# A change to a kernel

A Trainium2 kernel in raw Bass. Each change is traced through the code before it is run; then its result is given, and at the end why.

## The inputs

From the reference program:

~~~python
D_MODEL = 1024
BATCH = 1
SEQ = 256
DEPTH = 2
CHUNK = 64
D_MIX = D_MODEL
D_LRU = D_MIX // 2
LRU_BLOCKS = 8
LRU_BLOCK = D_LRU // LRU_BLOCKS
CONV_WIDTH = 4
LRU_C = 8.0
D_ATTN = D_MIX - D_LRU
HEAD_DIM = 64
N_Q_HEADS = D_ATTN // HEAD_DIM
N_KV_HEADS = 2
Q_PER_KV = N_Q_HEADS // N_KV_HEADS
D_KV = N_KV_HEADS * HEAD_DIM
WINDOW = 128
WINDOW_CHUNKS = WINDOW // CHUNK
BAND = WINDOW_CHUNKS * CHUNK
ROT_DIM = HEAD_DIM // 4
ROPE_THETA = 500000.0
MASK_VALUE = -1e30
OFF_GATE = D_LRU
OFF_Q = 2 * D_LRU
OFF_K = OFF_Q + D_ATTN
OFF_V = OFF_K + D_KV
D_IN = OFF_V + D_KV
D_FF = 2816
N_EXPERTS = 8
TOP_K = 2
D_FF_EXPERT = 2816
MOE_BLOCK = 256
N_DENSE = (DEPTH + 1) // 2
N_MOE = DEPTH // 2
DEEPNORM_ALPHA = (2 * DEPTH) ** 0.25
DEEPNORM_BETA = (8 * DEPTH) ** -0.25
LN_EPS = 1e-5
kernel_name = 'hybrid_rglru_swa_moe_deepnorm'
F32 = jnp.float32
~~~

The reference program's inputs, by name, type and shape:

~~~text
x: float32 [1, 256, 1024]
ln1_g: float32 [2, 1024]
ln1_b: float32 [2, 1024]
w_in: float32 [2, 1024, 1792]
conv_w: float32 [2, 4, 512]
conv_b: float32 [2, 512]
lru_wa: float32 [2, 8, 64, 64]
lru_ba: float32 [2, 512]
lru_wx: float32 [2, 8, 64, 64]
lru_bx: float32 [2, 512]
lru_lambda: float32 [2, 512]
attn_sink: float32 [2, 8]
w_out: float32 [2, 1024, 1024]
ln2_g: float32 [2, 1024]
ln2_b: float32 [2, 1024]
ffn_w_gate: float32 [1, 1024, 2816]
ffn_w_up: float32 [1, 1024, 2816]
ffn_w_down: float32 [1, 2816, 1024]
router_w: float32 [1, 1024, 8]
router_b: float32 [1, 8]
exp_w_gate: float32 [1, 8, 1024, 2816]
exp_w_up: float32 [1, 8, 1024, 2816]
exp_w_down: float32 [1, 8, 2816, 1024]
~~~

## The kernel

This version passes the check below. Parts that the changes do not touch are left out, as marked.

~~~python
from contextlib import ExitStack
import numpy as np
import concourse.bass as bass
from concourse import mybir
F32 = mybir.dt.float32
F32R = mybir.dt.float32r
I32 = mybir.dt.int32
U32 = mybir.dt.uint32
ALU = mybir.AluOpType
ACT = mybir.ActivationFunctionType
AX = mybir.AxisListType.X
P = 128
T = 256
NT = T // P
D = 1024
KT = D // P
DEPTH = 2
DLRU = 512
CT = DLRU // P
TAPS = 4
HD = 64
NH = 8
NKV = 2
CH = 64
ROT = 16
F = 2816
FC = 256
NCH = F // FC
NE = 8
ALPHA = float((2 * DEPTH) ** 0.25)
EPS = 1e-5
BIG = 1.0e6
PW = 2048
RING = 11
SPLIT = 3
HW = PW // 2
MIXP = 11
FFP = 3 * NCH
STREAM = 2 * MIXP + FFP
NPIECE = STREAM + NE * FFP
FFORDER = [("A", 0), ("B", 0)]
# ... lines 42 to 44 left out
STEP = {kc: i for i, kc in enumerate(FFORDER)}
H_AT = {STEP[("B", c)] + 1: c for c in range(NCH)}
T_AFTER = {(STEP[("A", 1)] if c == 0 else STEP[("D", c - 1)]): c for c in range(NCH - 1)}
HT_AT = {i + 1: c for i, c in T_AFTER.items()}
T_MID = STEP[("D", NCH - 2)]
SCAT_AFTER = {3: 0, 9: 1}
ACC_AT = {4: (0, 0), 7: (0, 1), 10: (1, 0), 13: (1, 1)}
ST_AFTER = 10
ST_AT = 11
S_AT = 14
GATHER_AFTER = {17: 0, 20: 1}
XG_AT = FFP - 1
WIDE = 128
NARROW = 64
CLASSES = "WNWNWNWN"
NJ = len(CLASSES)
EXTRA = 8
FIRST = NE - 1
FIRST_S_AT = 22
FIRST_GATHER_AFTER = {25: 0, 28: 1}
NTAB = NJ + EXTRA + 1
def piece_of(m):
    J, i = divmod(m, FFP)
    return CLASSES[J], J // 2, i
WARM = {"start": 8, "mixer": 2, "dense": 12, "last_mixer": 18, "tile": 20, "split": 9, "rank": 10, "slots": 5}
POOL_PIECES = (MIXP + 1, MIXP + FFP + 1)
CHANW = TAPS * CT + 4 * CT
PARW = CHANW + 2 * NH
class Steps:
    def __init__(self, eng, sem):
        self.eng, self.sem, self.base, self.k = eng, sem, 0, 0
    def link(self, ins):
        self.mark(ins)
        self.settle()
    def mark(self, ins):
        self.k += 1
        ins.then_inc(self.sem, 1)
    def settle(self):
        self.eng.wait_ge(self.sem, self.base + self.k)
def build(nc, W, x_d, par_d, wbd_d, gb_d, cst_d, rt_d, out_d):
    with ExitStack() as ctx:
        def sb(name, shape, dt=F32):
            return ctx.enter_context(nc.sbuf_tensor(name, shape, dt))
        def sem(name):
            return ctx.enter_context(nc.semaphore(name))
# ... lines 90 to 93 left out
        with nc.sbuf_tensor("ah", [P, KT * T], F32R) as ah:
# ... lines 95 to 97 left out
        hT = sb("hT", [P, 2, 2 * P])
        al = sb("al", [P, KT * T], F32R)
        hth = sb("hth", [P, NT, FC], F32R)
        htl = sb("htl", [P, NT, FC], F32R)
        ident = sb("ident", [P, P])
        par = sb("par", [P, DEPTH, PARW])
        cs = sb("cs", [P, NT, 2, ROT])
        nsp = sb("nsp", [P, 5, DEPTH, CT])
        sm = sb("sm", [P, 4, 16])
        bnst = sb("bnst", [P, NT, 2, 6])
        mv = sb("mv", [P, NT, 2])
        rstd = sb("rstd", [P, NT])
        eps = sb("eps", [P, 1])
        extra_i = sb("extra_i", [P, 1], I32)
        jobs_i = sb("jobs_i", [P, NTAB], I32)
        junk = sb("junk", [P, 9])
        with nc.sbuf_tensor("scr", [P, 10384], F32) as scr:
            pass
        rtab = sb("rtab", [P, 3 * P + KT * NE + NE])
        msc = sb("msc", [P, 272])
        S = sb("S", [P, NT, P], F32R)
        ST = sb("ST", [P, NT, P], F32R)
        he = sb("he", [P, FC])
        yh = sb("yh", [P, D], F32R)
        yl = sb("yl", [P, D], F32R)
# ... lines 123 to 128 left out
        xgl = al[:, 0:KT * P].rearrange("p (k s) -> p k s", k=KT)
        def region(first, n, pat=None, **kw):
            r = scr[:, first:first + n]
            return r.rearrange(pat, **kw) if pat else r
        wbd = region(0, 1024, pat="p (g c n) -> p g c n", g=2, c=CT)
        avec = region(0, 1024, pat="p (c t) -> p c t", c=CT)
        up = region(1024, 1040, pat="p (c t) -> p c t", c=CT)
        tmp = region(1024, 1024, pat="p (c t) -> p c t", c=CT)
        uc = region(2064, 1024, pat="p (c t) -> p c t", c=CT)
        ri = region(3088, 2048, pat="p (g c t) -> p g c t", g=2, c=CT)
        pt = region(3088, 2048, pat="p (b r q) -> p b r q", b=4, r=4)
        gel = region(5136, 1024, pat="p (c t) -> p c t", c=CT)
        qkv = region(6160, 1536, pat="p (t n) -> p t n", t=NT)
        kd = region(7696, 512, pat="p (t g n) -> p t g n", t=NT, g=NKV)
        pr = region(6160, 2048, pat="p (b r k) -> p b r k", b=4, r=4)
        sq = region(3088, D)
        z = region(8208, D)
        gb = region(6160, 2048, pat="p (a n) -> p a n", a=2)
        qT = region(8208, 1024, pat="p (r t) -> p r t", r=4)
        ropa = region(8208, 320, pat="p (t h n) -> p t h n", t=NT, h=10)
        ropb = region(8528, 320, pat="p (t h n) -> p t h n", t=NT, h=10)
        kT = region(9232, 640, pat="p (g t) -> p g t", g=NKV)
        vo = region(9872, 256, pat="p (t n) -> p t n", t=NT)
        ve = region(10128, 256, pat="p (t n) -> p t n", t=NT)
        hs = region(0, NT * FC, pat="p (t n) -> p t n", t=NT)
        tri = rtab[:, 0:P]
        ones = rtab[:, P:2 * P]
        iota = rtab[:, 2 * P:3 * P]
        rw = rtab[:, 3 * P:3 * P + KT * NE]
        rb = rtab[:, 3 * P + KT * NE:]
        rw2 = hth[:, 0, 0:KT * 2 * NE].rearrange("p (k a e) -> p k a e", k=KT, a=2)
        def small(first, n, pat=None, **kw):
            r = msc[:, first:first + n]
            return r.rearrange(pat, **kw) if pat else r
        lgs = he
        lg = small(0, 16, "p (t e) -> p t e", t=NT)
# ... lines 165 to 178 left out
        def tab(first, n=NE):
            return tabs[:, first:first + n]
        def grid(first):
            return tabs[:, first:first + NTAB * NE].rearrange("p (j e) -> p j e", j=NTAB)
# ... lines 183 to 192 left out
        bank = ctx.enter_context(nc.psum_tensor("bank", [P, 8, 512], F32))
# ... lines 194 to 222 left out
        v_rdy = sem("v_rdy")
        sq_rdy = sem("sq_rdy")
        ylru_rdy = sem("ylru_rdy")
        yh_rdy = sem("yh_rdy")
        yl_rdy = sem("yl_rdy")
        s_ps = sem("s_ps")
        s_max = sem("s_max")
        s_exp = sem("s_exp")
        es_rdy = sem("es_rdy")
        y_ps = sem("y_ps")
        mean_rdy = sem("mean_rdy")
        ss_rdy = sem("ss_rdy")
        eps_rdy = sem("eps_rdy")
        rw_h = sem("rw_h")
        rw_l = sem("rw_l")
        yh_sb = sem("yh_sb")
        xn_h = sem("xn_h")
        xn_l = sem("xn_l")
        acc0_rdy = sem("acc0_rdy")
        p_rdy = sem("p_rdy")
        pt_ps = sem("pt_ps")
        pt_sb = sem("pt_sb")
        o_ps = sem("o_ps")
        acc_done = sem("acc_done")
        wc_rdy = sem("wc_rdy")
# ... lines 248 to 285 left out
        dve_step = sem("dve_step")
# ... lines 287 to 290 left out
        SB = (0, 1, 7, 6)
        LB = (7, 1, 0, 6)
        def xbank(t, g):
            return 6 * t + g
# ... lines 295 to 344 left out
        def _(pool):
# ... lines 346 to 348 left out
            def low(p):
                for h in range(2):
                    pool.wait_ge(hi_rdy, 2 * p + h + 1)
                    nc.gpsimd.tensor_tensor(wlo[:, p % SPLIT, h * HW:(h + 1) * HW], raw[:, p % RING, h * HW:(h + 1) * HW],
                                            whi[:, p % SPLIT, h * HW:(h + 1) * HW].bitcast(F32),
                                            ALU.subtract).then_inc(pool_lo, 1)
            def job_tables():
# ... lines 356 to 358 left out
                G = nc.gpsimd
                ids = iota[:, 0:NE]
                def by_e(a):
                    return a.unsqueeze(2).broadcast_to([P, NE, NE])
                def by_f(a):
                    return a.unsqueeze(1).broadcast_to([P, NE, NE])
                def rows(a):
                    return a.unsqueeze(1).broadcast_to([P, NTAB, NE])
                def cols(a):
                    return a.unsqueeze(2).broadcast_to([P, NTAB, NE])
                def total(dst, src, via):
                    link(G.tensor_tensor(via[:, :, 0:4], src[:, :, 0:4], src[:, :, 4:8], ALU.add))
                    link(G.tensor_tensor(via[:, :, 0:2], via[:, :, 0:2], via[:, :, 2:4], ALU.add))
                    link(G.tensor_tensor(dst.unsqueeze(2), via[:, :, 0:1], via[:, :, 1:2], ALU.add))
# ... lines 373 to 412 left out
                for t in range(NT):
# ... lines 414 to 416 left out
                    if t == NT - 1:
                        ins.then_inc(tab_rdy, 1)
                    else:
                        link(ins)
# ... lines 421 to 424 left out
                for t in range(NT):
# ... lines 426 to 428 left out
                    if t == NT - 1:
                        ins.then_inc(tab_rdy, 1)
                    else:
                        link(ins)
            for l in range(DEPTH):
# ... lines 434 to 439 left out
                pool.wait_ge(pt_ps, 4 * (l + 1))
                pool.dma_start(gb.rearrange("p a n -> p (a n)"), gb_d[2 * l]).then_inc(gb_in, 16)
                if l == 0:
                    low(POOL_PIECES[0])
                pool.wait_ge(x_rdy, 2 * NT * (2 * l + 1))
                if l == 0:
                    pool.dma_start(gb.rearrange("p a n -> p (a n)"), gb_d[1]).then_inc(gb_in, 16)
                    low(POOL_PIECES[1])
                else:
# ... lines 449 to 452 left out
                    for n in range(2):
                        pool.wait_ge(acc_done, 1)
                        pool.wait_ge(ysc_rdy, n + 1)
                        sl = acc[:, 1, n * 512:(n + 1) * 512]
                        nc.gpsimd.tensor_tensor(sl, sl, ysc[:, n * 512:(n + 1) * 512], ALU.add).then_inc(acc1_rdy, 1)
                    for n in range(2):
                        pool.wait_ge(xs_rdy, n + 1)
                        sl = acc[:, 0, n * 512:(n + 1) * 512]
                        nc.gpsimd.tensor_tensor(sl, sl, gbx[:, 1, n * 512:(n + 1) * 512], ALU.add).then_inc(xb_rdy, 1)
        @block.tensor
        def _(pe):
            def piece(p, h=1):
                if p in POOL_PIECES:
                    pe.wait_ge(pool_lo, 2 * POOL_PIECES.index(p) + h + 1)
                else:
                    pe.wait_ge(lo_rdy, 2 * p + h + 1)
            def transpose_x(ph, t):
                for g in range(2):
                    if ph == 0:
                        pe.wait_ge(x_in[t], 16)
                        pe.wait_ge(ident_in, 16)
                    else:
                        pe.wait_ge(x_rdy, 2 * (NT * (ph - 1) + t) + g + 1)
                    for k in range(4):
                        last = nc.tensor.transpose(bank[:, xbank(t, g), k * P:(k + 1) * P],
                                                   x[:, t, (4 * g + k) * P:(4 * g + k + 1) * P], ident[:])
                    last.then_inc(xT_ps, 1)
            def keep_warm(n, b, src=ah[:, 4 * T:4 * T + 512]):
                for _ in range(n):
                    nc.tensor.matmul(bank[:, b, :], src[:, 0:P], src, start=True, stop=True)
            def split_ready(ph, t, g):
                pe.wait_ge(xTl_rdy, 4 * ph + 2 * t + g + 1)
            def three(out, sh, sl, mh, ml, first, last):
                nc.tensor.matmul(out, sh, mh, start=first, stop=False, skip_group_check=True)
                nc.tensor.matmul(out, sh, ml, start=False, stop=False, skip_group_check=True)
                return nc.tensor.matmul(out, sl, mh, start=False, stop=last, skip_group_check=True)
            def mixer(l):
                p0 = l * (MIXP + FFP)
                def wslot(p):
                    s = p % SPLIT
                    return (whi[:, s, :].rearrange("p (k n) -> p k n", k=KT),
                            wlo[:, s, :].rearrange("p (k n) -> p k n", k=KT))
                def channels(p, b):
                    piece(p)
                    wh, wl = wslot(p)
                    for c in range(2):
                        for k in range(KT):
                            last = three(bank[:, b, c * T:(c + 1) * T], wh[:, k, c * P:(c + 1) * P],
                                         wl[:, k, c * P:(c + 1) * P], xTh[:, k, :], xTl[:, k, :], k == 0, k == KT - 1)
                            if c and k % 4 == 3:
                                last.then_inc(used, 1)
                def rows(p, b, t, first=False):
                    wh, wl = wslot(p)
                    for k in range(KT):
                        if k % 4 == 0:
                            if first:
                                split_ready(2 * l, t, k // 4)
                            piece(p, k // 4)
                        last = three(bank[:, b, t * 256:(t + 1) * 256], xTh[:, k, t * P:(t + 1) * P],
                                     xTl[:, k, t * P:(t + 1) * P], wh[:, k, :], wl[:, k, :], k == 0, k == KT - 1)
                        if t == NT - 1 and k % 4 == 3:
                            last.then_inc(used, 1)
                def gates(cp):
                    pe.wait_ge(wbd_in, 16 * (l + 1))
                    pe.wait_ge(uc_rdy, CT * l + 2 * cp + 2)
                    for g in range(2):
                        b = cp if g == 0 else 7 - cp
                        for c in range(2):
                            last = nc.tensor.matmul(bank[:, b, c * T:(c + 1) * T], wbd[:, g, 2 * cp + c, :],
                                                    uc[:, 2 * cp + c, :], start=True, stop=True)
                        last.then_inc(gate_ps, 1)
                if l == 0:
                    pe.wait_ge(warm_rdy, 1)
                    keep_warm(WARM["start"], 6)
                else:
                    keep_warm(WARM["dense"], 6)
                transpose_x(2 * l, 0)
                if l == 0:
                    transpose_x(0, 1)
                rows(p0, 2, 0, True)
                if l:
                    transpose_x(2 * l, 1)
                rows(p0, 2, 1, True)
                channels(p0 + 1, 0)
                channels(p0 + 2, 1)
                def heads(j):
                    return lambda t, k: (xTh[:, 2 * j + k, t * P:(t + 1) * P], xTl[:, 2 * j + k, t * P:(t + 1) * P])
                for t in range(NT):
# ... lines 541 to 608 left out
            def down_half(p, act_t, last_piece, t, n, frees, signals):
                for k in range(2):
                    piece(p, k)
                    sh, sl = act_t(t, k)
                    at = slice(k * HW + n * 512, k * HW + (n + 1) * 512)
                    last = three(bank[:, 2 + 2 * t + n, :], sh, sl, whi[:, p % SPLIT, at], wlo[:, p % SPLIT, at],
                                 False, last_piece and k == 1)
                    if frees:
                        last.then_inc(used, 1)
                if signals and not frees:
                    last.then_inc(y_ps, 1)
            def down(p, act_t, first, last_piece, t):
                for k in range(2):
                    piece(p, k)
                    last = downmm(p % SPLIT, k, act_t(t, k), first and k == 0, last_piece and k == 1, t)
                    if t == NT - 1:
                        last.then_inc(used, 1)
# ... lines 626 to 639 left out
            def gate_up(slot, half, k, th, tl, t, b):
                wh = whi[:, slot, k * 512:(k + 1) * 512]
                wl = wlo[:, slot, k * 512:(k + 1) * 512]
                kk = 4 * half + k
                return three(bank[:, b, :], th[:, kk, t * P:(t + 1) * P], tl[:, kk, t * P:(t + 1) * P],
                             wh, wl, kk == 0, kk == KT - 1)
            def transpose_h(src, nt):
                for t in range(nt):
                    for k in range(2):
                        last = nc.tensor.transpose(bank[:, 6 + t, k * P:(k + 1) * P], src(t, k), ident[:])
                last.then_inc(hT_ps, 1)
            def dense():
                def gate_up_tile(i, half, t):
                    for k in range(4):
                        if k % 2 == 0:
                            piece(MIXP + i, k // 2)
                        last = gate_up((MIXP + i) % SPLIT, half, k, xTh, xTl, t, t)
                        if i == 1 and t == 0:
                            if k == 1:
                                transpose_x(1, 1)
                            if k == 3:
                                last.then_inc(gu0_ps, 1)
                        if t == NT - 1 and k % 2:
                            last.then_inc(used, 1)
                def turn_h(c):
                    pe.wait_ge(h_rdy, NT * (c + 1))
                    if c:
                        pe.wait_ge(hTl_rdy, c)
                    transpose_h(lambda t, k: hs[:, t, k * P:(k + 1) * P], NT)
                keep_warm(WARM["mixer"], 6)
                for t in range(NT):
                    if t == 0:
                        transpose_x(1, t)
                    for half in range(2):
                        split_ready(1, t, half)
                        gate_up_tile(half, half, t)
                for i, (kind, c) in enumerate(FFORDER[:T_MID]):
                    if i < 2:
                        continue
                    for t in range(NT):
                        if kind == "D":
                            if t == 0:
# ... lines 682 to 693 left out
                def even(t, k):
                    return h0[:, t, k * P:(k + 1) * P], l0[:, t, k * P:(k + 1) * P]
                def odd(t, k):
                    return h1[:, t, k * P:(k + 1) * P], l1[:, t, k * P:(k + 1) * P]
# ... lines 698 to 710 left out
            def gather(b, m):
                for k in range(4):
                    kk = 4 * b + k
                    for n, (t, a) in enumerate(((0, xnh), (0, xnl), (1, xnh), (1, xnl))):
                        last = nc.tensor.matmul(bank[:, 4 + b, k * P:k * P + m], a[:, t, kk * P:(kk + 1) * P],
                                                S[:, t, 0:m], start=(n == 0), stop=(n == 3))
                last.then_inc(xg_ps, 1)
            def scatter(t, n, b, k):
                nc.tensor.matmul(bank[:, b, :], ST[0:k, t, :], yh[0:k, n * 512:(n + 1) * 512], start=True, stop=False)
                nc.tensor.matmul(bank[:, b, :], ST[0:k, t, :], yl[0:k, n * 512:(n + 1) * 512], start=False,
                                 stop=True).then_inc(sc_ps, 1)
# ... lines 722 to 740 left out
            def between(i, J, wide, wide_before, wide_after, first):
                if i in SCAT_AFTER and not first:
                    t = SCAT_AFTER[i]
                    if t == 0:
                        pe.wait_ge(yl_sb, J)
                        pe.wait_ge(st_sb, J)
                    else:
                        pe.wait_ge(acc_rdy, J * 4 - 2)
                    scatter(t, 0, 4, WIDE if wide_before else NARROW)
                    scatter(t, 1, 5, WIDE if wide_before else NARROW)
                if i == ST_AFTER:
                    n = WIDE if wide else NARROW
                    for t in range(NT):
                        last = nc.tensor.transpose(bank[0:n, 7, t * P:(t + 1) * P], S[:, t, 0:n].bitcast(F32), ident[:])
                    last.then_inc(st_ps, 1)
                halves = FIRST_GATHER_AFTER if first else GATHER_AFTER
                if i in halves:
                    if not first:
                        pe.wait_ge(acc_rdy, J * 4)
                    pe.wait_ge(S_rdy, J + 2)
                    gather(halves[i], WIDE if wide_after else NARROW)
            def wide_job(J, n, first):
                def turn_h(c):
                    pe.wait_ge(h_rdy, NT * NCH + J * NCH + c + 1)
                    transpose_h(lambda t, k: he[:, k * P:(k + 1) * P], 1)
# ... lines 766 to 791 left out
                def turn_h(c):
                    pe.wait_ge(h_rdy, J * NCH + (NT * NCH + c + 1))
                    for n in range(2):
                        last = nc.tensor.matmul(bank[n * NARROW:(n + 1) * NARROW, 6, 0:P],
                                                he[:, n * NARROW:(n + 1) * NARROW], ident[:], start=True, stop=True)
                    last.then_inc(hT_ps, 1)
# ... lines 798 to 804 left out
                            pe.wait_ge(hT_sb, n * NCH + (c + 1))
                        if kind != "D" and c == 0 and h == 0:
                            pe.wait_ge(xga_sb if kind == "A" else xgb_sb, n + 1)
                        last = narrow_piece(kind, c, slot, h)
                        if h:
                            last.then_inc(freed, 1)
                        if i == T_MID and h == 0:
                            turn_h(NCH - 1)
                    if i in T_AFTER:
                        turn_h(T_AFTER[i])
                    between(i, J, False, wide_before, wide_after, False)
            def router():
                keep_warm(WARM["last_mixer"], 6)
                transpose_x(3, 0)
                keep_warm(WARM["tile"], 6, htl[:, :, :].rearrange("p t n -> p (t n)"))
                transpose_x(3, 1)
                keep_warm(WARM["split"], 3, htl[:, :, :].rearrange("p t n -> p (t n)"))
                split_ready(3, 1, 1)
                pe.wait_ge(rw_l, 1)
                for k in range(KT):
                    nc.tensor.matmul(bank[0:2 * NE, 2, 0:T], rw2[:, k].rearrange("p a e -> p (a e)"), xTh[:, k, :],
                                     start=k == 0, stop=False, skip_group_check=True)
                    last = nc.tensor.matmul(bank[0:NE, 2, 0:T], rw2[:, k, 0, :], xTl[:, k, :], start=False,
                                            stop=k == KT - 1, skip_group_check=True)
                last.then_inc(lgT_ps, 1)
                pe.wait_ge(lgT_sb, 1)
                for t in range(NT):
                    nc.tensor.transpose(bank[:, 3, 3 * NE + 2 * t * NE:3 * NE + 2 * (t + 1) * NE],
                                        lgs[0:2 * NE, t * P:(t + 1) * P], ident[0:2 * NE, 0:2 * NE]).then_inc(lg_ps, 1)
                keep_warm(WARM["rank"], 4)
                pe.wait_ge(mk_rdy, 1)
                nc.tensor.matmul(bank[:, 3, 0:NE], tri, mk[:, 0, :], start=True, stop=True)
                nc.tensor.matmul(bank[:, 3, NE:2 * NE], ones, mk[:, 0, :], start=True, stop=False)
                nc.tensor.matmul(bank[:, 3, NE:2 * NE], tri, mk[:, 1, :], start=False, stop=True)
                nc.tensor.matmul(bank[:, 3, 2 * NE:3 * NE], ones, mk[:, 0, :], start=True, stop=False)
                nc.tensor.matmul(bank[:, 3, 2 * NE:3 * NE], ones, mk[:, 1, :], start=False,
                                 stop=True).then_inc(pos_ps, 1)
                keep_warm(WARM["slots"], 4)
            mixer(0)
            dense()
            mixer(1)
            router()
            pe.wait_ge(S_rdy, 1)
# ... lines 848 to 868 left out
        def _(act):
            act.dma_start(ident[:], cst_d[:, 0:P]).then_inc(ident_in, 16)
            act.dma_start(x[:, 1, :], x_d[1]).then_inc(x_in[1], 16)
            def hi_half(p, h):
                if h == 0:
                    act.wait_ge(raw_in[p % RING], 16 * (p // RING + 1))
                if p >= SPLIT:
                    act.wait_ge(used, 2 * (p - SPLIT) + h + 1)
                nc.scalar.activation(whi[:, p % SPLIT, h * HW:(h + 1) * HW], raw[:, p % RING, h * HW:(h + 1) * HW],
                                     ACT.Copy).then_inc(hi_rdy, 1)
            def hi(p):
                for h in range(2):
                    hi_half(p, h)
            def split_x(ph, t):
                for g in range(2):
                    act.wait_ge(xT_ps, 4 * ph + 2 * t + g + 1)
                    nc.scalar.activation(xTh[:, 4 * g:4 * g + 4, t * P:(t + 1) * P],
                                         bank[:, xbank(t, g), :].rearrange("p (k t) -> p k t", k=4),
                                         ACT.Copy).then_inc(xTh_rdy, 1)
            def std(ph, split):
                if ph % 2:
                    nc.scalar.activation(junk[:, ph:ph + 1], ident[:, 0:1], ACT.Sqrt)
                for t in range(NT):
                    act.wait_ge(mean_rdy, NT * ph + t + 1)
                    nc.scalar.activation(sq, x[:, t, :], ACT.Square, bias=mv[:, t, 0:1],
                                         accum_out=mv[:, t, 1:2]).then_inc(ss_rdy, 1)
                    act.wait_ge(ss_rdy, NT * ph + t + 1)
                    if ph == 0:
                        act.wait_ge(eps_rdy, 1)
                    nc.scalar.activation(rstd[:, t:t + 1], mv[:, t, 1:2], ACT.Sqrt, bias=eps[:, 0:1],
                                         scale=1.0 / D).then_inc(std_rdy, 1)
                    if split:
                        split_x(ph + 1, t)
                    if ph == 2:
                        act.wait_ge(x_rdy, 2 * (2 * NT + t + 1))
                        nc.scalar.activation(xnh[:, t, :], x[:, t, :], ACT.Copy).then_inc(xn_h, 1)
            def mixer(l):
                p0 = l * (MIXP + FFP)
                if l == 0:
                    split_x(0, 0)
                    hi_half(0, 0)
                    split_x(0, 1)
# ... lines 911 to 915 left out
                def rows_out(j, b, o):
                    act.wait_ge(used, 2 * (p0 + j + 1))
                    nc.scalar.activation(qkv[:, :, o * 256:(o + 1) * 256],
                                         bank[:, b, :].rearrange("p (t n) -> p t n", t=NT),
                                         ACT.Copy).then_inc(qkv_sb, 1)
                    hi(p0 + j + 3)
                def sigmoids(cp):
                    for g in range(2):
                        b = cp if g == 0 else 7 - cp
                        act.wait_ge(gate_ps, 4 * l + 2 * cp + g + 1)
                        for c in range(2):
                            o = TAPS * CT + (1 + g) * CT + 2 * cp + c
                            last = nc.scalar.activation(ri[:, g, 2 * cp + c, :], bank[:, b, c * T:(c + 1) * T],
                                                        ACT.Sigmoid, bias=par[:, l, o:o + 1])
                        last.then_inc(sig_rdy, 1)
# ... lines 931 to 948 left out
                def gelu(j):
                    act.wait_ge(used, 2 * (p0 + 6 + j))
                    nc.scalar.activation(gel[:, 2 * j:2 * j + 2, :],
                                         bank[:, 5 + j, :].rearrange("p (c t) -> p c t", c=2),
                                         ACT.Gelu_apprx_tanh).then_inc(gelu_rdy, 1)
# ... lines 954 to 960 left out
                act.wait_ge(v_rdy, l + 1)
                nc.scalar.activation(ri[:, 0], tmp[:], ACT.Sqrt).then_inc(sq_rdy, 1)
                gelu(0)
                act.wait_ge(used, 2 * (p0 + 7))
# ... lines 965 to 998 left out
                std(2 * l, True)
            def dense():
                def high_h(c):
                    act.wait_ge(hT_ps, c + 1)
                    nc.scalar.activation(hbuf[c % 2][0], bank[:, 6:8, 0:FC], ACT.Copy).then_inc(hTh_rdy, 1)
# ... lines 1004 to 1030 left out
            for t in range(NT):
                nc.scalar.activation(acc[:, t, :], x[:, t, :], ACT.Copy, scale=ALPHA).then_inc(acc0_rdy, 1)
            def rows_wide(J, n):
                for b in range(2):
                    act.wait_ge(xg_ps, 2 * J + b + 1)
                    nc.scalar.activation(xgh[:, 4 * b:4 * b + 4], bank[:, 4 + b, :].rearrange("p (k s) -> p k s", k=4),
                                         ACT.Copy).then_inc(xgh_rdy, 1)
            def rows_narrow(J):
                act.wait_ge(xg_ps, 2 * J + 1)
                nc.scalar.activation(xg[:, 0:4, :], bank[:, 4, :].rearrange("p (k s) -> p k s", k=4)[:, :, 0:NARROW],
                                     ACT.Copy).then_inc(xga_sb, 1)
            def expert_split(J, n, i, h):
                q = STREAM + n * FFP + i
                if h == 0:
                    act.wait_ge(raw_in[i % RING], J * (16 * FFP // RING) + 16 * (STREAM // RING + i // RING + 1))
                act.wait_ge(used, 2 * (q - SPLIT) + h + 1)
                nc.scalar.activation(whi[:, q % SPLIT, h * HW:(h + 1) * HW], raw[:, i % RING, h * HW:(h + 1) * HW],
                                     ACT.Copy).then_inc(hi_rdy, 1)
            def copy_ST(J, n):
                act.wait_ge(st_ps, J + 1)
                nc.scalar.activation(ST[0:n], bank[0:n, 7, 0:2 * P].rearrange("p (t n) -> p t n", t=NT),
                                     ACT.Copy).then_inc(st_sb, 1)
            def y_high(J, wide_before):
                if wide_before:
                    nc.scalar.activation(yh[:], bank[:, 2:4, :].rearrange("p b n -> p (b n)"), ACT.Copy).then_inc(yh_sb, 1)
                else:
                    for n in range(2):
                        last = nc.scalar.activation(yh[0:NARROW, n * 512:(n + 1) * 512],
                                                    bank[n * NARROW:(n + 1) * NARROW, 2, :], ACT.Copy)
                    last.then_inc(yh_sb, 1)
            def wide_job(J, n, first):
                def high_h(c):
                    act.wait_ge(hT_ps, NCH + J * NCH + c + 1)
                    nc.scalar.activation(hth[:, c % 2, :], bank[:, 6, 0:FC], ACT.Copy).then_inc(hTh_rdy, 1)
                def silu(c):
                    act.wait_ge(used, 2 * (STREAM + n * FFP + STEP[("B", c)] + 1))
                    act.wait_ge(hT_ps, NCH + J * NCH + c)
                    nc.scalar.activation(he[:], bank[:, c % 2, 0:FC], ACT.Silu).then_inc(silu_rdy, 1)
# ... lines 1069 to 1088 left out
                def turned(c):
                    act.wait_ge(hT_ps, J * NCH + (NCH + c + 1))
                    nc.scalar.activation(hT[:, c % 2, 0:P], bank[:, 6, 0:P], ACT.Copy).then_inc(hT_sb, 1)
                def silu(c):
                    act.wait_ge(freed, n * FFP + (STEP[("B", c)] + 1))
                    nc.scalar.activation(he[:, 0:P], bank[:, c % 2, 0:P], ACT.Silu).then_inc(silu_rdy, 1)
# ... lines 1095 to 1137 left out
            act.wait_ge(var_rdy, 1)
            nc.scalar.activation(rstd[:, 0:1], mv[:, 0, 1:2], ACT.Sqrt).then_inc(std_rdy, 1)
            act.wait_ge(rs_rdy, 1)
            for n in range(2):
                act.wait_ge(xc_rdy, n + 1)
                sl = acc[:, 0, n * 512:(n + 1) * 512]
                nc.scalar.activation(sl, sl, ACT.Copy, scale=rstd[:, 0:1]).then_inc(xs_rdy, 1)
            act.wait_ge(var_rdy, 2)
            nc.scalar.activation(rstd[:, 1:2], mv[:, 1, 1:2], ACT.Sqrt).then_inc(std_rdy, 1)
        @block.vector
        def _(dve):
            chain = Steps(dve, dve_step)
            link = chain.link
            V = nc.vector
            def lo_half(p, h):
                after_pool = h == 0 and p - 1 in POOL_PIECES
                if after_pool:
                    dve.wait_ge(pool_lo, 2 * POOL_PIECES.index(p - 1) + 2)
                dve.wait_ge(hi_rdy, 2 * p + h + 1)
                V.tensor_tensor(wlo[:, p % SPLIT, h * HW:(h + 1) * HW], raw[:, p % RING, h * HW:(h + 1) * HW],
                                whi[:, p % SPLIT, h * HW:(h + 1) * HW].bitcast(F32),
                                ALU.subtract).then_inc(lo_rdy, 3 if after_pool else 1)
            def lo(p):
                for h in range(2):
                    lo_half(p, h)
            def split_x(ph, t):
                for g in range(2):
                    dve.wait_ge(xTh_rdy, 4 * ph + 2 * t + g + 1)
                    V.tensor_tensor(xTl[:, 4 * g:4 * g + 4, t * P:(t + 1) * P],
                                    bank[:, xbank(t, g), :].rearrange("p (k t) -> p k t", k=4),
                                    xTh[:, 4 * g:4 * g + 4, t * P:(t + 1) * P].bitcast(F32),
                                    ALU.subtract).then_inc(xTl_rdy, 1)
            def low_x(t):
                dve.wait_ge(xn_h, t + 1)
                V.tensor_tensor(xnl[:, t, :], x[:, t, :], xnh[:, t, :].bitcast(F32), ALU.subtract).then_inc(xn_l, 1)
            def norm(ph, last_piece):
                def start(t):
                    for n in range(2):
                        if t == 1 and n == 1:
                            dve.wait_ge(used, 2 * last_piece)
                        else:
                            dve.wait_ge(y_ps, 3 * ph + 2 * t + n + 1)
                        sl = x[:, t, n * 512:(n + 1) * 512]
                        chain.mark(V.scalar_tensor_tensor(sl, sl, ALPHA, bank[:, 2 + 2 * t + n, :], ALU.mult, ALU.add,
                                                          accum_out=bnst[:, t, n, 0:1]))
                    chain.settle()
                    V.tensor_scalar(mv[:, t, 0:1], bnst[:, t, 0, 0:1], bnst[:, t, 1, 0:1], -1.0 / D, ALU.add,
                                    ALU.mult).then_inc(mean_rdy, 1)
                def scale(t):
                    dve.wait_ge(gb_in, 16 * (ph + 1))
                    dve.wait_ge(mean_rdy, NT * ph + t + 1)
                    marks = []
                    for n in range(2):
                        at = slice(n * 512, (n + 1) * 512)
                        chain.mark(V.scalar_tensor_tensor(z[:, at], x[:, t, at], mv[:, t, 0:1], gb[:, 0, at],
                                                          ALU.add, ALU.mult))
                        marks.append(chain.base + chain.k)
                    dve.wait_ge(std_rdy, NT * ph + t + 1)
                    link(V.reciprocal(rstd[:, t:t + 1], rstd[:, t:t + 1]))
                    for n in range(2):
                        at = slice(n * 512, (n + 1) * 512)
                        V.scalar_tensor_tensor(x[:, t, at], z[:, at], rstd[:, t:t + 1], gb[:, 1, at],
                                               ALU.mult, ALU.add).then_inc(x_rdy, 1)
                start(0)
                scale(0)
                start(1)
                if ph < 2:
                    split_x(ph + 1, 0)
                scale(1)
                if ph == 2:
                    split_x(ph + 1, 0)
                split_x(ph + 1, 1)
                if ph == 2:
                    for t in range(NT):
                        low_x(t)
            def last_stats(t):
                for n in range(2):
                    chain.mark(V.bn_stats(bnst[:, t, n, :], acc[:, t, n * 512:(n + 1) * 512]))
                chain.settle()
                link(V.bn_aggr(mv[:, t, :], bnst[:, t].rearrange("p a b -> p (a b)")))
                V.tensor_scalar_add(mv[:, t, 1:2], mv[:, t, 1:2], EPS).then_inc(var_rdy, 1)
            def last_scale(t):
                dve.wait_ge(gb_in, 16 * 4)
                marks = []
                for n in range(2):
                    sl = acc[:, t, n * 512:(n + 1) * 512]
                    chain.mark(V.scalar_tensor_tensor(sl, sl, mv[:, t, 0:1], gbx[:, 0, n * 512:(n + 1) * 512],
                                                      ALU.subtract, ALU.mult))
                    marks.append(chain.base + chain.k)
                dve.wait_ge(std_rdy, NT * 3 + t + 1)
                link(V.reciprocal(rstd[:, t:t + 1], rstd[:, t:t + 1]))
                for n in range(2):
                    sl = acc[:, t, n * 512:(n + 1) * 512]
                    dve.wait_ge(chain.sem, marks[n])
                    V.scalar_tensor_tensor(sl, sl, rstd[:, t:t + 1], gbx[:, 1, n * 512:(n + 1) * 512],
                                           ALU.mult, ALU.add).then_inc(x_rdy, 1)
            def softplus():
                dve.wait_ge(par_in, 16)
                lam = par[:, :, TAPS * CT + 3 * CT:TAPS * CT + 4 * CT]
                link(V.tensor_scalar(nsp[:, 0], lam, -1.0, None, ALU.mult))
                V.tensor_tensor(nsp[:, 1], nsp[:, 0], lam, ALU.max).then_inc(nsp_rdy, 1)
# ... lines 1239 to 1246 left out
                for n in (13, 11, 9, 7, 5, 3, 1):
                    link(V.tensor_tensor(q, q, s2, ALU.mult))
                    link(V.tensor_scalar(q, q, 1.0 / n, None, ALU.add))
                link(V.tensor_tensor(q, q, s, ALU.mult))
                link(V.tensor_scalar(s, nsp[:, 0], 0.0, 8.0, ALU.max, ALU.mult))
                link(V.scalar_tensor_tensor(q, q, 16.0, s, ALU.mult, ALU.add))
                V.tensor_scalar(nsp[:, 0], q, -1.0, None, ALU.mult).then_inc(nsp_rdy, 1)
            def mixer(l):
                p0 = l * (MIXP + FFP)
                pl = par[:, l, :]
                if l == 0:
                    V.memset(ah[:, 4 * T:4 * T + 512].bitcast(F32), 0.0).then_inc(warm_rdy, 1)
                    V.memset(eps[:], EPS).then_inc(eps_rdy, 1)
                V.memset(up[:, :, 0:TAPS], 0.0).then_inc(dve_step, 1)
                V.memset(kT[:, :, 0:CH], 0.0).then_inc(dve_step, 1)
                V.memset(ve[CH:P, 0, :], 0.0).then_inc(dve_step, 1)
                chain.k += 3
                dve.wait_ge(dve_step, chain.base + chain.k)
                if l == 0:
                    split_x(0, 0)
                    lo_half(0, 0)
                    split_x(0, 1)
                    lo_half(0, 1)
                    lo(1)
                    softplus()
# ... lines 1272 to 1275 left out
                for j in range(2):
                    dve.wait_ge(u_sb, 2 * l + j + 1)
                    for tap in range(TAPS):
                        for c in (2 * j, 2 * j + 1):
# ... lines 1280 to 1285 left out
                            else:
                                dve.wait_ge(chain.sem, chain.base + chain.k - 1)
                                ins = V.scalar_tensor_tensor(uc[:, c, :], src, w, uc[:, c, :], ALU.mult, ALU.add)
                                if tap == TAPS - 1:
                                    ins.then_inc(uc_rdy, 1)
                                    if c % 2 == 0:
                                        dve.wait_ge(chain.sem, chain.base + chain.k)
                                else:
                                    ins.then_inc(chain.sem, 1)
                                    chain.k += 1
                    lo(p0 + 4 + j)
# ... lines 1297 to 1321 left out
                def low_y(g):
                    dve.wait_ge(yh_rdy, 4 * l + g + 1)
                    V.tensor_tensor(xTl[:, 2 * g:2 * g + 2, :], tmp[:, 2 * g:2 * g + 2, :],
                                    xTh[:, 2 * g:2 * g + 2, :].bitcast(F32), ALU.subtract).then_inc(yl_rdy, 1)
                dve.wait_ge(sq_rdy, l + 1)
                link(V.tensor_tensor(ri[:, 1], ri[:, 1], ri[:, 0], ALU.mult))
                for g in range(2):
# ... lines 1329 to 1332 left out
                    if g:
                        low_y(0)
                    dve.wait_ge(chain.sem, chain.base + chain.k)
                    dve.wait_ge(gelu_rdy, 2 * l + g + 1)
                    V.tensor_tensor(tmp[:, 2 * g:2 * g + 2, :], tmp[:, 2 * g:2 * g + 2, :], gel[:, 2 * g:2 * g + 2, :],
# ... lines 1338 to 1371 left out
                norm(2 * l, p0 + MIXP)
            def dense():
                def low_h(c):
                    dve.wait_ge(hTh_rdy, c + 1)
                    hh, hl = hbuf[c % 2]
                    V.tensor_tensor(hl, bank[:, 6:8, 0:FC], hh.bitcast(F32), ALU.subtract).then_inc(hTl_rdy, 1)
# ... lines 1378 to 1415 left out
            def tables():
# ... lines 1417 to 1421 left out
                for t in range(NT):
# ... lines 1423 to 1425 left out
                    if t == NT - 1:
                        ins.then_inc(cnt_rdy, 1)
                    else:
                        link(ins)
            def one_hot(places, n):
                for t in range(NT):
                    ins = V.tensor_scalar(S[:, t, 0:n], iota[:, 0:n], places[t], None, ALU.is_equal)
                ins.then_inc(S_rdy, 1)
            def rows_wide(J, n):
                for b in range(2):
                    dve.wait_ge(xgh_rdy, 2 * n + b + 1)
                    V.tensor_tensor(xgl[:, 4 * b:4 * b + 4], bank[:, 4 + b, :].rearrange("p (k s) -> p k s", k=4),
                                    xgh[:, 4 * b:4 * b + 4].bitcast(F32), ALU.subtract).then_inc(xgl_rdy, 1)
            def rows_narrow(J):
                dve.wait_ge(xg_ps, 2 * J + 2)
                V.tensor_copy(xg[:, 4:8, :], bank[:, 5, :].rearrange("p (k s) -> p k s", k=4)[:, :, 0:NARROW]
                              ).then_inc(xgb_sb, 1)
            def add_up(count, t, n, b, w):
                dve.wait_ge(sc_ps, count)
                sl = acc[:, t, n * 512:(n + 1) * 512]
                V.scalar_tensor_tensor(sl, bank[:, b, :], w, sl, ALU.mult, ALU.add).then_inc(acc_rdy, 1)
            def expert_split(n, i, h):
                q = STREAM + n * FFP + i
                dve.wait_ge(hi_rdy, 2 * q + h + 1)
                V.tensor_tensor(wlo[:, q % SPLIT, h * HW:(h + 1) * HW], raw[:, i % RING, h * HW:(h + 1) * HW],
                                whi[:, q % SPLIT, h * HW:(h + 1) * HW].bitcast(F32), ALU.subtract).then_inc(lo_rdy, 1)
            def y_low(J, wide_before):
                dve.wait_ge(yh_sb, J)
                if wide_before:
                    V.tensor_tensor(yl[:], bank[:, 2:4, :].rearrange("p b n -> p (b n)"), yh[:].bitcast(F32),
                                    ALU.subtract).then_inc(yl_sb, 1)
                else:
                    for n in range(2):
                        at = slice(n * 512, (n + 1) * 512)
                        last = V.tensor_tensor(yl[0:NARROW, at], bank[n * NARROW:(n + 1) * NARROW, 2, :],
                                               yh[0:NARROW, at].bitcast(F32), ALU.subtract)
                    last.then_inc(yl_sb, 1)
            def wide_job(J, n, first):
                def make_h(c):
                    dve.wait_ge(silu_rdy, NT * NCH + J * NCH + c + 1)
                    V.tensor_tensor(he[:], he[:], bank[:, c % 2, FC:2 * FC], ALU.mult).then_inc(h_rdy, 1)
                def low_h(c):
                    dve.wait_ge(hTh_rdy, NCH + n * NCH + c + 1)
                    V.tensor_tensor(htl[:, c % 2, :], bank[:, 6, 0:FC], hth[:, c % 2, :].bitcast(F32),
                                    ALU.subtract).then_inc(hTl_rdy, 1)
# ... lines 1471 to 1494 left out
                def make_h(c):
                    dve.wait_ge(silu_rdy, J * NCH + (NT * NCH + c + 1))
                    V.tensor_tensor(he[:, 0:P], he[:, 0:P], bank[:, c % 2, P:2 * P], ALU.mult).then_inc(h_rdy, 1)
# ... lines 1498 to 1532 left out
            LINKS = 2
# ... lines 1534 to 1544 left out
            dve.wait_ge(acc_rdy, extra * 4 + (4 * NJ - 4))
            V.memset(rstd[:], 0.0).then_inc(acc_done, 1)
            dve.wait_ge(freed, extra * FFP + NJ // 2 * FFP)
            V.tensor_copy(y32[0:NARROW, 512:D], bank[NARROW:2 * NARROW, 2, :]).then_inc(y_tail, 1)
# ... lines 1549 to 1554 left out
            for n in range(2):
# ... lines 1556 to 1558 left out
                if n == 0:
                    dve.wait_ge(std_rdy, 3 * NT + 1)
                    V.reciprocal(rstd[:, 0:1], rstd[:, 0:1]).then_inc(rs_rdy, 1)
            dve.wait_ge(acc1_rdy, NT)
            last_stats(1)
            last_scale(1)
def pack_weights(v):
    W = np.empty((NPIECE, P, PW), np.float32)
    at = 0
    def ff(wg, wu, wd, at):
        g = wg.reshape(2, 4, P, NCH, FC)
        u = wu.reshape(2, 4, P, NCH, FC)
        d = wd.reshape(NCH, 2, P, D)
        for i, (kind, c) in enumerate(FFORDER):
            if kind == "D":
                W[at + i] = d[c].transpose(1, 0, 2).reshape(P, PW)
            else:
                h = "AB".index(kind)
                dst = W[at + i].reshape(P, 4, 2, FC)
                dst[:, :, 0] = g[h, :, :, c].transpose(1, 0, 2)
                dst[:, :, 1] = u[h, :, :, c].transpose(1, 0, 2)
# ... lines 1580 to 1596 left out
def kernel(**inputs):
# ... lines 1598 to 1600 left out
    W = pack_weights(v)
# ... lines 1602 to 1615 left out
    gb = np.empty((2 * DEPTH, P, 2, D), np.float32)
# ... lines 1617 to 1637 left out
    aps = [nc.dram_tensor(k, a.shape, F32, kind="ExternalInput").ap() for k, a in arrays.items()]
    out = nc.dram_tensor("out_d", (NT, P, D), F32, kind="ExternalOutput").ap()
# ... lines 1640 to 1643 left out
~~~

## The check

Each version is built for the chip and then run in the instruction-level simulator with its race detector on. The run must end, and the outputs must be finite and agree with the reference within bounds. A version can fail by a data race, a semaphore race, a deadlock, NaN or inf, wrong values, a read of memory that it has not written, or a refusal by the build. The simulator fills memory that was never written with NaN and refuses most reads of bytes that still belong to an earlier tile.

## Change 1, to the kernel above

~~~diff
--- before.py
+++ after.py
@@ -142,7 +142,6 @@
         kd = region(7696, 512, pat="p (t g n) -> p t g n", t=NT, g=NKV)
         pr = region(6160, 2048, pat="p (b r k) -> p b r k", b=4, r=4)
         sq = region(3088, D)
-        z = region(8208, D)
         gb = region(6160, 2048, pat="p (a n) -> p a n", a=2)
         qT = region(8208, 1024, pat="p (r t) -> p r t", r=4)
         ropa = region(8208, 320, pat="p (t h n) -> p t h n", t=NT, h=10)
@@ -525,7 +524,7 @@
                     pe.wait_ge(warm_rdy, 1)
                     keep_warm(WARM["start"], 6)
                 else:
-                    keep_warm(WARM["dense"], 6)
+                    keep_warm(WARM["dense"], 0)
                 transpose_x(2 * l, 0)
                 if l == 0:
                     transpose_x(0, 1)
@@ -666,7 +665,7 @@
                     if c:
                         pe.wait_ge(hTl_rdy, c)
                     transpose_h(lambda t, k: hs[:, t, k * P:(k + 1) * P], NT)
-                keep_warm(WARM["mixer"], 6)
+                keep_warm(WARM["mixer"], 0)
                 for t in range(NT):
                     if t == 0:
                         transpose_x(1, t)
@@ -814,7 +813,7 @@
                         turn_h(T_AFTER[i])
                     between(i, J, False, wide_before, wide_after, False)
             def router():
-                keep_warm(WARM["last_mixer"], 6)
+                keep_warm(WARM["last_mixer"], 0)
                 transpose_x(3, 0)
                 keep_warm(WARM["tile"], 6, htl[:, :, :].rearrange("p t n -> p (t n)"))
                 transpose_x(3, 1)
@@ -890,7 +889,7 @@
                     nc.scalar.activation(junk[:, ph:ph + 1], ident[:, 0:1], ACT.Sqrt)
                 for t in range(NT):
                     act.wait_ge(mean_rdy, NT * ph + t + 1)
-                    nc.scalar.activation(sq, x[:, t, :], ACT.Square, bias=mv[:, t, 0:1],
+                    nc.scalar.activation(sq, bank[:, 2 + 2 * t:4 + 2 * t, :].rearrange("p b n -> p (b n)"), ACT.Square, bias=mv[:, t, 0:1],
                                          accum_out=mv[:, t, 1:2]).then_inc(ss_rdy, 1)
                     act.wait_ge(ss_rdy, NT * ph + t + 1)
                     if ph == 0:
@@ -1177,8 +1176,8 @@
                             dve.wait_ge(used, 2 * last_piece)
                         else:
                             dve.wait_ge(y_ps, 3 * ph + 2 * t + n + 1)
-                        sl = x[:, t, n * 512:(n + 1) * 512]
-                        chain.mark(V.scalar_tensor_tensor(sl, sl, ALPHA, bank[:, 2 + 2 * t + n, :], ALU.mult, ALU.add,
+                        y = bank[:, 2 + 2 * t + n, :]
+                        chain.mark(V.scalar_tensor_tensor(y, x[:, t, n * 512:(n + 1) * 512], ALPHA, y, ALU.mult, ALU.add,
                                                           accum_out=bnst[:, t, n, 0:1]))
                     chain.settle()
                     V.tensor_scalar(mv[:, t, 0:1], bnst[:, t, 0, 0:1], bnst[:, t, 1, 0:1], -1.0 / D, ALU.add,
@@ -1186,17 +1185,15 @@
                 def scale(t):
                     dve.wait_ge(gb_in, 16 * (ph + 1))
                     dve.wait_ge(mean_rdy, NT * ph + t + 1)
-                    marks = []
+                    zb = 2 if t else 6
                     for n in range(2):
-                        at = slice(n * 512, (n + 1) * 512)
-                        chain.mark(V.scalar_tensor_tensor(z[:, at], x[:, t, at], mv[:, t, 0:1], gb[:, 0, at],
-                                                          ALU.add, ALU.mult))
-                        marks.append(chain.base + chain.k)
+                        chain.mark(V.scalar_tensor_tensor(bank[:, zb + n, :], bank[:, 2 + 2 * t + n, :], mv[:, t, 0:1],
+                                                          gb[:, 0, n * 512:(n + 1) * 512], ALU.add, ALU.mult))
                     dve.wait_ge(std_rdy, NT * ph + t + 1)
                     link(V.reciprocal(rstd[:, t:t + 1], rstd[:, t:t + 1]))
                     for n in range(2):
                         at = slice(n * 512, (n + 1) * 512)
-                        V.scalar_tensor_tensor(x[:, t, at], z[:, at], rstd[:, t:t + 1], gb[:, 1, at],
+                        V.scalar_tensor_tensor(x[:, t, at], bank[:, zb + n, :], rstd[:, t:t + 1], gb[:, 1, at],
                                                ALU.mult, ALU.add).then_inc(x_rdy, 1)
                 start(0)
                 scale(0)
~~~

### Trace

1. The diff, hunk by hunk.
 - The name `z` (scr columns 8208 to 9231) is removed.
 - PE `mixer`: the `WARM["dense"]` matmuls into bank 6 go into bank 0 instead.
 - PE `dense`: the `WARM["mixer"]` matmuls into bank 6 go into bank 0 instead.
 - PE `router`: the `WARM["last_mixer"]` matmuls into bank 6 go into bank 0 instead.
 - ACT `std`: Square reads banks 2+2t and 3+2t instead of `x[:, t, :]`.
 - DVE `start`: alpha*x + y is written in place over y in bank 2+2t+n; `x` is no longer written there.
 - DVE `scale`: the z product goes to banks `zb + n`, which are 6, 7 for t=0 and 2, 3 for t=1; the last operation reads it there. `marks` goes.

2. Are the operands legal? In `start`, in0 is `x` in SBUF and in1 is the bank, so one tensor input is in PSUM. In `scale` the first operation has the bank and `gb` from SBUF, with `mv` as pointer scalar; the second has the bank and `gb`. Every write is fp32. The Square reads [128, 1024] fp32 over two banks, a shape `y_high` also uses. The Trainium skill allows VectorE at most one PSUM tensor input, which holds here. No refusal follows.

3. Does any printed use of `z` or `marks` remain in `norm`? The last operation now reads `bank[:, zb + n, :]`, and the printed `marks` in `last_scale` is its own list. The z write is followed by `link(V.reciprocal(...))`, whose `settle` waits for every mark so far, the two z writes included. The read of z on the same engine is therefore ordered. The reader of `x` in the next layer still gets `x` from the final write. Closed.

4. Are banks 6 and 7 free when `scale(0)` writes them? `start(0)` waits `y_ps` for t=0. PE matmuls complete in program order, so earlier PE writes into 6 and 7 are finished. The warm matmuls of the three changed calls now write bank 0, and the later PE writer is `transpose_x(ph, 1)`, which waits for `x_rdy` of tile 1, and DVE raises that after `scale(0)`. In `router`, `keep_warm(WARM["tile"], 6, ...)` follows `transpose_x(3, 0)`, which waits `x_rdy` up to 2*(2*2+0)+2 = 10. That count needs both final operations of `scale(0)` in phase 2, so z in bank 6 has been read. The three moved warm groups are the ones that would have met z in bank 6. Closed on the printed lines.

5. Phase 0, tile 0: does ACT's Square meet DVE on banks 2 and 3? DVE raises `mean_rdy` to 1 after `chain.settle()`, so the data in banks 2 and 3 is complete.
 ACT then waits `act.wait_ge(mean_rdy, NT * ph + t + 1)`, value 1, and reads `bank[:, 2:4, :]`.
 DVE in `scale(0)` waits `gb_in` at 16 and the same `mean_rdy` at 1, then reads banks 2 and 3 as in0 of the z operation.
 DVE's next wait on ACT is `std_rdy`, and it stands after both z operations. Nothing therefore orders the Square and these reads, and both become ready on the same increment. Before the change both read `x` in SBUF.
 The Trainium skill's PSUM page states that ScalarE and VectorE on one bank and quadrant at once raise a collision, a read against a read included. Both cover all four quadrants. A late `gb_in` could separate them in time, but it is not an ordering. The same holds for tile 1 on banks 4 and 5. This is an unordered PSUM bank conflict.

6. Is the write of z for tile 1 into banks 2 and 3 ordered after the Square of tile 0? `scale(0)` waited `std_rdy` for tile 0, ACT raises that after `ss_rdy`, and `ss_rdy` comes from the Square. Closed for ACT.

7. Is it ordered against PE? Phase 0: `dense` gates write banks 0 and 1, and the down products on banks 2 to 5 come after `transpose_x(1, 1)`, which waits for `x_rdy` of tile 1, after the last z read. Closed. Phase 2: `router` writes bank 2 only after `split_ready(3, 1, 1)`. Closed.
 Phase 1 differs. In `mixer(1)`, PE runs `transpose_x(2, 0)`, then `rows(p0, 2, 0, True)`, and only then `transpose_x(2 * l, 1)`. The rows matmuls write `bank[:, 2, 0:256]`. Their waits are `split_ready(2, 0, g)`, which is `xTl_rdy` at 9 and 10, and `piece(44, h)`, which is `lo_rdy` at 89 and 90.
 On DVE, `norm(1, ...)` runs `start(1)`, then `split_x(2, 0)`, which raises `xTl_rdy` to 9 and 10, then `scale(1)`, which writes and reads z in bank 2.

8. Could `lo_rdy` of piece 44 come after `scale(1)` and so order them? The DVE lines of `dense` that make it are left out. The printed lines still decide it: `norm(1)` itself ends with `split_x(2, 1)`, which needs `xTh_rdy` from ACT, which needs `xT_ps` from `transpose_x(2, 1)`, which PE issues after `rows(p0, 2, 0, True)`. Piece 44 is not in `POOL_PIECES` (12 and 45), so its low half comes from DVE. If DVE made it after `norm(1)`, the passing kernel would be stuck; `norm` contains no such call. The low half therefore precedes `norm(1)`, and no wait holds PE back from bank 2 while `scale(1)` uses it.
 PE writes columns 0 to 255 of bank 2, and z for n=0 covers columns 0 to 511 of that bank. This is a write-write and write-read race on the same bytes. It can also destroy the tile-0 q rows or z, but the unordered access is met before values are compared.

9. Does the new code add a circular wait? `start(1)` waits `used` and `y_ps` as before, the `std_rdy` chain is unchanged, and moving the warm matmuls to bank 0 takes no signal away. No deadlock follows.

10. Two faults stand. The first met is in phase 0: Square on ACT and the z operation on DVE read banks 2 and 3 unordered after one `mean_rdy`. The second, in phase 1, is a plain overlap of PE's rows in bank 2 with z of tile 1, unordered on every schedule. Both are accesses to the same PSUM that nothing orders, so the forecast is that the race detector stops this version.

Verdict before the run: it fails with a data race (chance of passing: 4 in 100).

### Result

The version failed with a data race.

~~~text
PsumBankConflict: PSUM bank conflict (core 0): Activation READ(bank) and the earlier DVE READ(bank) both use PSUM bank 2, partitions 0-31, and nothing orders them: the earlier instruction is DVE instruction #134 and engine Activation is only synchronized with DVE instructions through #133.
Prior Instruction I-11368 : DVE TensorScalarPtr wait:S[mean_rdy]>=1 out=[dt.float32@bank_set+3072:[[4096, 128], [1, 512]]] in=[dt.float32@bank_set+1024:[[4096, 128], [1, 512]], dt.float32@mv_set:[[4, 128], [1, 1]], dt.float32@scr_set+6160:[[10384, 128], [1, 512]]] op0=AluOpType.add reverse0=False op1=AluOpType.mult reverse1=False apply_transpose=False is_tensor_scalar_addr=False is_scalar_tensor_tensor=True is_tensor_tensor_scan=False negate_second_output=False  update:S[dve_step]++1
Current Instruction I-9403 : ACT Activation wait:S[mean_rdy]>=1 out=[dt.float32@scr_set+3088:[[10384, 128], [1, 1024]], dt.float32@mv_set+1:[[4, 128], [1, 1]]] in=[dt.float32@bank_set+1024:[[4096, 128], [1, 1024]], dt.float32@mv_set:[[4, 128], [1, 1]], 1, 0] func=ActivationFunctionType.Square  update:S[ss_rdy]++1
~~~

## Trying a fix

Step 5 found this: DVE #134, the first z operation, and ACT's Square both read bank 2 after `mean_rdy` 1; ACT is synchronized only through #133. DVE must await the Square. Step 7's overlap in bank 2 needs z of tile 1 elsewhere; its own banks 4, 5 suffice.

~~~diff
--- before.py
+++ after.py
@@ -1186,5 +1186,6 @@
                     dve.wait_ge(gb_in, 16 * (ph + 1))
                     dve.wait_ge(mean_rdy, NT * ph + t + 1)
-                    zb = 2 if t else 6
+                    dve.wait_ge(ss_rdy, NT * ph + t + 1)
+                    zb = 4 if t else 6
                     for n in range(2):
                         chain.mark(V.scalar_tensor_tensor(bank[:, zb + n, :], bank[:, 2 + 2 * t + n, :], mv[:, t, 0:1],
~~~

`ss_rdy` rises by one per tile, so `NT * ph + t + 1` names the right Square, and that Square needs no signal from this tile's `scale`. Tile 1's z replaces its own input; PE reaches banks 4 and 5 again only behind `transpose_x(ph + 1, 1)`, likely in left-out lines too. PE's `rows` keep bank 2. The remaining risk is a left-out user of banks 4 to 7, which weighs little. Chance of passing: 88 in 100.

The patched version passed the check.

The pass bears out the `ss_rdy` wait, which cures the reported conflict; the patched version was not run on a chip. It gives up the overlap of both z products with the Square. "DVE must await the Square" is too strong: ACT waiting for the products would also order the pair. "Needs z of tile 1 elsewhere" is too strong as well: a wait that held PE's `rows` in `mixer(1)` until `scale(1)` had read its z in bank 2 would also have ordered them. Moving tile 1's z to banks 4 and 5 takes it off PE's bank 2, but no run tested that line alone, and the forecast guessed at left-out users of banks 4 to 7.

## Why change 1 failed

The rule that decides is on the Trainium skill's PSUM page: ScalarE and VectorE on one bank and quadrant at once collide, read against read included. Before the change the Square and the product read `x` in SBUF, so they shared no PSUM bank.

The page measured wrong data and status 1004 on trn2 when such accesses overlap, so results on a chip can be wrong. The chip was not run.

The trace in hindsight. The forecast was right. Step 5 decided it: both readers become ready on `mean_rdy` at 1, and `std_rdy` comes too late to separate them. Recounted: `xTl_rdy` 9 and 10, `lo_rdy` 89 and 90, `x_rdy` 10 and pool pieces 12 and 45 all hold. Step 7's phase 0 ordering and step 8's account of where piece 44 is split lean partly on left-out `dense` lines. The second fault, z of tile 1 in bank 2 against PE's rows, was never reported: the first run stopped in phase 0, and the patched version no longer has it, since `zb = 4` keeps tile 1's z in banks 4 and 5.

To carry over. When an operand moves from SBUF to PSUM, check that waits order it against every access by another of TensorE, ScalarE and VectorE to the same bank and quadrant, even if both only read or touch different bytes.
